# A change to a kernel

A Trainium2 kernel in raw Bass. Each change is traced through the code before it is run; then its result is given, and at the end why.

## The inputs

From the reference program:

~~~python
D_MODEL = 1024
BATCH = 1
SEQ = 256
DEPTH = 1
GRID_W = 64
CTX_LEN = 256
EPS = 1e-6
POS_BASE = 10000.0
N_MOD = 6
GLA_HEADS = 4
GLA_DK = 64
GLA_DV = 128
GLA_RANK = 16
GLA_GATE_NORM = 16.0
GLA_CHUNK = 64
GLA_QK_W = GLA_HEADS * GLA_DK
GLA_V_W = GLA_HEADS * GLA_DV
HY_WIDTH = D_MODEL - GLA_V_W
HY_ORDER = 2
HY_BANDS = 16
HY_EMB = 2 * HY_BANDS + 1
HY_HIDDEN = 64
HY_SHORT = 3
HY_MIN_DECAY = math.log(1e-2) / 1.5
HY_MAX_DECAY = math.log(1e-2) / 0.3
HY_FILTER_SCALE = 0.02
PROJ_SPLITS = (GLA_QK_W, 2 * GLA_QK_W, 2 * GLA_QK_W + GLA_V_W, 2 * GLA_QK_W + 2 * GLA_V_W,
               2 * GLA_QK_W + 2 * GLA_V_W + GLA_RANK, 2 * GLA_QK_W + 2 * GLA_V_W + 2 * GLA_RANK)
D_IN = 2 * GLA_QK_W + 2 * GLA_V_W + 2 * GLA_RANK + (HY_ORDER + 1) * HY_WIDTH
N_EXPERTS = 16
EC_FACTOR = 2
D_EXPERT = 1024
DEPTH_2 = 2
HEAD_DIM = 64
MLA_HEADS = 8
MLA_Q_RANK = 256
MLA_KV_RANK = 128
MLA_NOPE = 64
MLA_ROPE = 32
MLA_V = 64
DSA_HEADS = 4
IDX_HEADS = 8
IDX_DIM = 32
DIL_HEADS = 4
def setup_inputs(seed=0):
    out = dict(first_inputs(seed))
    for name, value in second_inputs(seed + 1).items():
        if name != "x":
            out[name + "_2"] = value
    return out
def setup_inputs(seed=0):
    import zlib
    import numpy as np
    out = dict(_drawn_inputs(seed))
    spreads = {}
    factors = {'c_ctx': 3.165,
     'norm_mix_g': 3.926,
     'gla_ba_f': 4.954,
     'gla_ba_b': 5.014,
     'gla_norm_g': 6.502,
     'hy_conv_b': 3.17,
     'hy_freq': 5.948,
     'norm_ffn_g': 4.985,
     'mla_q_norm_2': 8.0,
     'mla_kv_norm_2': 6.723,
     'router_group_b_2': 8.0,
     'router_expert_b_2': 8.0}
    for name, (base, spread) in spreads.items():
        noise = np.random.default_rng([zlib.crc32(name.encode()), seed]).standard_normal(out[name].shape)
        drawn = base * np.exp(spread * noise) if base else spread * noise
        out[name] = jnp.asarray(drawn.astype(out[name].dtype))
    for name, factor in factors.items():
        out[name] = (out[name] * factor).astype(out[name].dtype)
    return out
~~~

## The kernel

This version passes the check below. Parts that the changes do not touch are left out, as marked.

~~~python
import contextlib
import numpy as np
import concourse.bass as bass
from concourse import mybir
F32 = mybir.dt.float32
I32 = mybir.dt.int32
ALU = mybir.AluOpType
ACT = mybir.ActivationFunctionType
AX = mybir.AxisListType
NS = 6
NM = 3
N_MIX = 12 + 3 + 3 + 2
N_BLOCKS = N_MIX + 96 + 2 * (1 + 1 + 1 + 2 + 3 + 2 + 48)
SLOT = 4096
TWO_PI = 2.0 * np.pi
RND = 12582912.0
PI_CLAMP = 3.1415925
NEG = -1e30
LOWEST = -3e38
ALPHA = float((2.0 * 2) ** 0.25)
COLS = 53200
def columns(items):
    at, out = 0, {}
    for name, n in items:
        out[name] = (at, n)
        at += n
    return out, at
# ... lines 28 to 34 stand in the diff
])
P2, P2N = columns([
# ... lines 37 to 42 left out
COST = dict(ada=4, hy=8, ht=2, sp=8, ut=2, cv=16, ic=4, q=8, k=8, v=16, g=8, csum=8, xsum=8, a=8, b=20, kt=14, st=20, qk=16, scr=4, o=8, osum=10,
            kx=8, cq=16, ckv=8, cqsum=2, kvsum=1, kpe=2, vm=2, qa=4, km=2, qb=2, ca=16, cb=2, kir=2, vc=13, bkr=1, ix=1, tk=2,
# ... lines 45 to 112 left out
    out, last = {}, [None] * n
# ... lines 114 to 117 left out
RAW = in_turn(MIX2, ("qa", "ca", "da"), 3)
TMP = in_turn(MIX2, ("qb", "cb", "db"), 2)
RELU = in_turn(MIX2, ("ix",), 2)
PROB = in_turn(MIX2, ("sc",), 3)
TURNED = in_turn(MIX2, ("tr",), 2)
YE_SLOT, MT_SLOT = 7, 8
SLOTS = [0, 1, 2, 3] * 2 + [0, 1, 2] * 4 + [4, 5, 6, YE_SLOT, 0, 1, 2, MT_SLOT] + [4, 5, 6, 0, 1, 2] * 14 + [4, 5, 6, 0] \
# ... lines 125 to 133 left out
        self.count, self.latest, self.stage = {}, {}, "hy"
# ... lines 135 to 140 left out
        now = (self.sem(name), self.count[name])
# ... lines 142 to 148 left out
    def land(self, name, *key):
        return self._up(name, key, 16)[0], 16
    def note(self, engine, *key):
        self.value[key] = self.latest[engine]
    def now(self, engine):
        return self.latest[engine]
    def at(self, *key):
        if self.counting and key not in self.value:
            return None, 1
        return self.value[key]
# ... lines 159 to 162 left out
    reciprocal = tensor_reduce = memset = max = match_replace = bn_stats = bn_aggr = copy_predicated = tensor_tensor_scan = _any
# ... lines 164 to 170 left out
        self.of = {}
        self.start()
    def start(self):
        self.i, self.last, self.held = 0, [None] * 8, {}
    def take(self, *key):
        while self.i % 8 in self.held.values():
            self.i += 1
        b = self.i % 8
        self.i += 1
        before, self.last[b], self.of[key] = self.last[b], key, b
        return b, before
    def hold(self, *key):
        self.held[key] = self.of[key]
    def release(self, *key):
        del self.held[key]
# ... lines 186 to 190 left out
        self.A, self.top = A, 0
    def at(self, off, *dims):
        n = int(np.prod(dims))
        assert off + n <= COLS, (off, n)
        ap = self.A[:, off:off + n]
        if len(dims) == 1:
            return ap
        ls = "abcd"[:len(dims)]
        return ap.rearrange(f"p ({' '.join(ls)}) -> p {' '.join(ls)}", **dict(zip(ls, dims)))
    def take(self, *dims):
        self.top += int(np.prod(dims))
        return self.at(self.top - int(np.prod(dims)), *dims)
def bc(ap, shape):
    return ap.to_broadcast(shape)
# ... lines 205 to 207 left out
def program(nc, ring_d, n_blocks, p1_d, p2_d, pf_d, xT_d, cT_d, pos_d, out_d):
    order, slot_read = [], []
    with contextlib.ExitStack() as ctx:
        A = ctx.enter_context(nc.sbuf_tensor("A", [128, COLS], F32))
        PS = ctx.enter_context(nc.psum_tensor("PS", [128, 8, 512], F32))
        sig = Signals(nc, ctx)
        up, land, at, now, note = sig.up, sig.land, sig.at, sig.now, sig.note
        banks = Banks()
        def bank(*key):
            return PS[:, banks.of[key], :]
# ... lines 218 to 225 stand in the diff
        o1 = mem.top
        take(P1N)
        ARENA, ARENA2 = mem.top, o1 + P1["c2"][0]
        EPS6, EPS5 = STAT[:, 60:61], STAT[:, 61:62]
        def p1(name, *dims):
            off, n = P1[name]
            return V(o1 + off, *(dims or (n,)))
        def p2(name, *dims):
# ... lines 234 to 236 left out
        mem.top = NM * SLOT
# ... lines 238 to 242 left out
        mem.top = ARENA
# ... lines 244 to 254 left out
        mem.top = f0
# ... lines 256 to 258 left out
        SP = take(2, 4, 2, 128)
        SC = take(2, 2, 128)
# ... lines 261 to 271 left out
        mem.top = ARENA
# ... lines 273 to 276 left out
        PVT = take(4, 256)
        YE = take(4, 1024)
# ... lines 279 to 284 left out
        BN1, MV1, MS1, RS1 = take(2, 4, 6), take(2, 2), take(2), take(2)
        ROUT = STAT[:, 40:56]
        RING += [YE.rearrange("p a b -> p (a b)"), V(Mo, SLOT)]
# ... lines 288 to 300 stand in the diff
        VC = take(2, 840)
        SCO, SC2, M8b = take(384), take(384), take(8)
        raws = [take(2, 256) for _ in range(3)]
        tmps = [take(2, 256) for _ in range(2)]
# ... lines 305 to 307 left out
        mem.top = (NS - 1) * SLOT
        PB = [take(3, 384) for _ in range(3)]
        KPR, KPT = take(256), take(256)
        assert mem.top <= NS * SLOT
# ... lines 312 to 319 stand in the diff
        XSo = mem.top
        XS2 = [take(8, 256) for _ in range(2)]
        YEo = mem.top
# ... lines 323 to 329 left out
        BN, MV, NR, SD, NMU = take(2, 4, 6), take(2, 2), take(4), take(2), take(4)
        RS, NMR, NM1 = NR[:, 0:2], NR[:, 2:4], NMU[:, 2:4]
# ... lines 332 to 337 left out
        GH, PEN, GE = [take(2, 4) for _ in range(3)]
        LM, LMR, E32 = [take(2, 32) for _ in range(3)]
        MX, MR, YB = take(2, 8), take(2, 8), take(2, 256)
# ... lines 341 to 347 stand in the diff
        rtw, rtb = p1("rtw", 2, 8, 36), p1("rtb", 2, 36)
        rsum = V(MODo, 2, 36)
# ... lines 350 to 378 left out
        def tensor(g):
            def full(*key):
                return up("pe", "full", *key)
            def fresh(*key, hold=False):
                b, before = banks.take(*key)
                if hold:
                    banks.hold(*key)
                if before:
                    g.wait_ge(*at(*before))
                return PS[:, b, :]
# ... lines 389 to 395 left out
            def group(out, pairs):
                for n, (l, r) in enumerate(pairs):
                    ins = g.matmul(out, l, r, start=n == 0, stop=n == len(pairs) - 1)
                return ins
            def turn(out, in_):
                k = in_.shape[0]
                return g.transpose(out, in_, ident[0:k, 0:k])
            def column_sum(src, nk, key, parts):
                ps = fresh(*key)
                for k in range(nk):
                    if k % (nk // len(parts)) == 0:
                        g.wait_ge(*at(*parts[k // (nk // len(parts))]))
                    ins = g.matmul(ps[:, 0:256], ONES, src[:, k, :], start=k == 0, stop=k == nk - 1)
                ins.then_inc(*full(*key))
            def across(key, w, c0, m, src):
                ps = fresh(*key)
                group(ps[0:m, 0:256], [(w[:, k, c0:c0 + m], src[:, k, :]) for k in range(8)]).then_inc(*full(*key))
# ... lines 413 to 672 left out
            def weights_turned(x):
# ... lines 674 to 677 left out
                ins.then_inc(*full("pvt", x))
# ... lines 679 to 684 left out
            g.wait_ge(*at("pos"))
            for ti in range(2):
# ... lines 687 to 692 stand in the diff
                        ps = fresh("gu", x, half, mat)
                        four_experts(ps, (("w_gate", "w_up")[mat], x, half), ("gu", x, half, mat),
# ... lines 695 to 697 left out
                    for j in range(4):
                        ins = turn(ps[:, j * 128:(j + 1) * 128], SIL[half][:, j * 128:(j + 1) * 128])
# ... lines 700 to 705 stand in the diff
                g.wait_ge(*at("hidt", x, 1))
# ... lines 707 to 729 stand in the diff
            def load(name, *key, n=SLOT):
                w, i = weights(*key, n=n)
# ... lines 732 to 743 stand in the diff
                    ins = group(ps[:, j * 256:(j + 1) * 256], [(w[:, k, c0 + j * 128:c0 + (j + 1) * 128], X[:, k, :]) for k in range(8)])
                ins.then_inc(*full(*key))
            def rotated(key, raw, matrix, m):
                ps = fresh(*key)
                g.wait_ge(*at("p2"))
# ... lines 749 to 916 left out
            def turned_rows(b):
                ps = fresh("xtt", l, b)
                g.wait_ge(*at("wo", l, b))
                for ti in range(2):
                    for j in range(2):
                        ins = turn(ps[:, ti * 256 + j * 128:ti * 256 + j * 128 + 128], X[:, 2 * b + j, ti * 128:(ti + 1) * 128])
                ins.then_inc(*full("xtt", l, b))
                for k in (2 * b, 2 * b + 1):
                    for ti in range(2):
                        ins = g.matmul(bank("lg", l)[:, ti * 36:(ti + 1) * 36], X[:, k, ti * 128:(ti + 1) * 128], rtw[:, l, k, :],
                                       start=k == 0 and ti == 0, stop=k == 7, skip_group_check=True)
                return ins
# ... lines 929 to 950 left out
        def experts_pe(g, l, weights, arrived, finished, group, turn, full):
            sig.stage = f"e{l}"
            state = dict(i=0)
            def high(*key):
                b = 4 + state["i"] % 4
                state["i"] += 1
                before, banks.last[b], banks.of[key] = banks.last[b], key, b
                if before:
                    g.wait_ge(*at(*before))
                return PS[:, b, :]
# ... lines 961 to 1044 left out
            for p in range(16 + 3):
# ... lines 1046 to 1061 left out
                if p % 4 == 3 and p < 16:
                    ps = high("pgt", l, p // 4)
# ... lines 1064 to 1079 stand in the diff
            with g.If(g.value_load(FLG[0:1, 0:1].bitcast(I32)) > 0):
                sig.stage = f"x{l}"
# ... lines 1082 to 1104 left out
        def vector(v):
            def out(*key):
                return up("dve", *key)
            def settle():
                v.wait_ge(*now("dve"))
            def full(*key):
                v.wait_ge(*at("full", *key))
            def reduce_angle(x, k):
                v.tensor_scalar(k, x, float(1.0 / TWO_PI), RND, ALU.mult, ALU.add).then_inc(*out())
                settle()
                v.tensor_scalar(k, k, -RND, None, ALU.add).then_inc(*out())
                c1, c2 = 6.28125, float(np.float32(int((TWO_PI - 6.28125) * 2 ** 20) / 2 ** 20))
                for c in (c1, c2, float(TWO_PI - c1 - c2)):
                    settle()
                    v.scalar_tensor_tensor(out=x, in0=k, scalar=-c, in1=x, op0=ALU.mult, op1=ALU.add).then_inc(*out())
                settle()
                return v.tensor_scalar(x, x, PI_CLAMP, -PI_CLAMP, ALU.min, ALU.max)
            def scale_rows(dst, src, rstd, key, nk=8):
                v.reciprocal(rstd, rstd).then_inc(*out())
                settle()
                n = 2 if nk == 8 else 1
                for j in range(n):
                    k0, k1 = j * nk // n, (j + 1) * nk // n
                    v.tensor_tensor(dst[:, k0:k1, :], src[:, k0:k1, :], bc(rstd.rearrange("p (o t) -> p o t", o=1), [128, k1 - k0, 256]),
                                    ALU.mult).then_inc(*out(*key, j))
            def affine(dst, src, sc, bi, key):
                v.wait_ge(*at(*key, "n", 1))
                for k in range(4, 8):
                    ins = v.tensor_scalar(dst[:, k, :], src[:, k, :], sc[:, k:k + 1], bi[:, k:k + 1], ALU.mult, ALU.add)
                ins.then_inc(*out(*key, 1))
            def square(dst, src, *key):
                v.tensor_tensor(dst[:, 4:8, :], src[:, 4:8, :], src[:, 4:8, :], ALU.mult).then_inc(*out(*key))
# ... lines 1137 to 1373 left out
            v.tensor_tensor_scan(POS[0:16, :], bc(p1("one")[0:16, :], [16, 256]), SEL_[0:16, :], 0.0, ALU.mult, ALU.add).then_inc(*out())
# ... lines 1375 to 1394 left out
            settle()
            for ti in range(2):
# ... lines 1397 to 1402 stand in the diff
                    v.wait_ge(*at("gu", x, half, 0))
# ... lines 1404 to 1464 stand in the diff
                m, shape = src.shape[0], list(src.shape)
                sn, cs = [bc(TB[src_rows(src), tab, x, :].rearrange("p (o t) -> p o t", o=1), shape) for x in (1, 0)]
                v.tensor_tensor(tmp, ps, sn, ALU.mult).then_inc(*out(*key))
                v.tensor_tensor(dst, src, cs, ALU.mult).then_inc(*out())
# ... lines 1469 to 1472 left out
            def rotate_two(step, raw, m, dst, tab, done):
                v.wait_ge(*at("tables"))
# ... lines 1475 to 1606 left out
            def sums(b):
                full("xtt", l, b)
                for ti in range(2):
                    ins = v.bn_stats(BN[:, ti, b, :], bank("xtt", l, b)[:, ti * 256:(ti + 1) * 256])
                ins.then_inc(*out("bn", l, b))
# ... lines 1612 to 1689 left out
        def experts_dve(v, l, out, settle, full):
# ... lines 1691 to 1744 left out
                    v.tensor_copy(XGT[:, x, 512:1024], PS[:, 2 * (x % 2) + 1, :]).then_inc(*out("yg", l, x, 1))
# ... lines 1746 to 1751 left out
            for p in range(16 + 3):
# ... lines 1753 to 1766 left out
                if p >= 3:
# ... lines 1768 to 1773 stand in the diff
                                        ALU.is_gt).then_inc(*out())
                        v.tensor_scalar(GOG[:, ti, :], PSX[:, ti, 0:4], float(CAP) + 0.5, None, ALU.is_gt).then_inc(*out())
# ... lines 1776 to 1779 left out
                    v.tensor_reduce(out=S8[:, 13, 0:1], in_=GOV.rearrange("p t g e -> p (t g e)"), op=ALU.add, axis=AX.X, negate=False) \
# ... lines 1781 to 1791 stand in the diff
            with v.If(v.value_load(FLG[0:1, 0:1].bitcast(I32)) > 0):
                sig.stage = f"x{l}"
# ... lines 1794 to 1799 left out
                for e in range(32):
                    v.wait_ge(*at("full", "xgb", l, e))
                    v.tensor_copy(GB1, PS[:, 4, 0:256]).then_inc(*up("dve"))
                    v.wait_ge(*at("xsg", l, e))
                    v.tensor_tensor(XSG, XSG, PS[:, 6, :].rearrange("p (f t) -> p f t", f=2), ALU.mult).then_inc(*up("dve"))
# ... lines 1805 to 1812 left out
        def scalar(s):
            def out(*key):
                return up("act", *key)
            def settle():
                s.wait_ge(*now("act"))
            def full(*key):
                s.wait_ge(*at("full", *key))
            def square(dst, src, *key, n=4):
                s.activation(dst[:, 0:n, :], src[:, 0:n, :], ACT.Square, bias=0.0, scale=1.0).then_inc(*out(*key))
            def root(dst, key, nk=8, eps=EPS6):
                full(*key)
                s.activation(dst, bank(*key)[:, 0:256], ACT.Sqrt, bias=eps, scale=1.0 / (128 * nk)).then_inc(*out(*key))
            def affine(dst, src, sc, bi, key):
                s.wait_ge(*at(*key, "n", 0))
                for k in range(4):
                    ins = s.activation(dst[:, k, :], src[:, k, :], ACT.Identity, bias=bi[:, k:k + 1], scale=sc[:, k:k + 1])
                ins.then_inc(*out(*key, 0))
# ... lines 1830 to 1944 left out
            def normed(ti):
                s.activation(HT[:, ti, :], HT[:, ti, :], ACT.Copy, bias=0.0, scale=RS1[:, ti:ti + 1]).then_inc(*out("hn", ti))
            def slots(x):
                full("xs", x, 0)
                for d in range(4):
                    ins = s.activation(XS[:, d, x * 128:(x + 1) * 128], bank("xs", x, 0)[:, d * 128:(d + 1) * 128], ACT.Identity,
# ... lines 1951 to 1956 stand in the diff
            normed(0)
# ... lines 1958 to 1961 left out
            for x in range(4):
                for half in range(2):
# ... lines 1964 to 1975 stand in the diff
                s.activation(PVT[:, x, :], bank("pvt", x)[:, 0:256], ACT.Copy).then_inc(*out("pvt", x))
# ... lines 1977 to 2009 stand in the diff
                for x in ("pe", "dve"):
                    s.wait_ge(*(at("layer_end", l - 1, x) if l else at("moe_end", x)))
                full("kx", l)
                s.activation(KX, bank("kx", l)[:, 0:256], ACT.Copy).then_inc(*out("kx", l))
            def cq():
                full("cq", l)
                s.activation(CQ, bank("cq", l).rearrange("p (a b) -> p a b", a=2), ACT.Copy).then_inc(*out("cq", l))
            def ckv():
                full("ckv", l)
                s.activation(CKV[:, 0, :], bank("ckv", l)[:, 0:256], ACT.Copy).then_inc(*out("ckv", l))
# ... lines 2020 to 2086 left out
            def turned_rows(b):
                full("xtt", l, b)
                s.wait_ge(*at("bn", l, b))
                s.activation(XTT[:, :, b * 256:(b + 1) * 256], bank("xtt", l, b).rearrange("p (t c) -> p t c", t=2), ACT.Copy) \
                    .then_inc(*out("xtt", l, b))
# ... lines 2092 to 2104 left out
            s.activation(SEL2[:, :, 0:4], GH, ACT.Copy).then_inc(*out("sel2", l, 0))
# ... lines 2106 to 2110 left out
            ins.then_inc(*out("gexp", l))
            s.wait_ge(*at("psx", l))
# ... lines 2113 to 2119 stand in the diff
                if half == 0:
                    full("xgt", l, x, half)
                    s.activation(XGT[:, x, 0:512], bank("xgt", l, x, half), ACT.Copy).then_inc(*out("xgt", l, x, half))
            def expert_gather(u, part):
# ... lines 2124 to 2126 left out
                for j in range(2):
                    d = part * 4 + j
                    gain, bias = [p1(name)[:, 8 * l + d:8 * l + d + 1] for name in ("ln1g", "ln1b")]
                    ins = s.activation(XS2[u % 2][:, d, :], bank("xs2", l, u, part, 0)[:, j * 256:(j + 1) * 256], ACT.Identity, bias=bias, scale=gain)
                ins.then_inc(*out("xs2", l, u, part, 0))
            def normed_rows(j):
                s.wait_ge(*at("yn", l, j))
                for k in (2 * j, 2 * j + 1):
                    gain, bias = [p1(name)[:, 8 * l + k:8 * l + k + 1] for name in ("ln1g", "ln1b")]
# ... lines 2136 to 2195 left out
        def sync(q):
# ... lines 2197 to 2203 left out
            for i, (key, n) in enumerate(order):
                if i == 1:
                    q.dma_start(M, cT_d.rearrange("p (k t) -> p k t", k=8)).then_inc(*land("in3", "ctx"))
                elif i == 2:
                    for name, dst, sem in (("CB", CB, "in4"), ("CF", CF, "in11")):
                        c = PF[name][0]
                        q.dma_start(dst, pf_d[:, c:c + 1024].rearrange("p (a b) -> p a b", a=2)).then_inc(*land(sem, name))
                if block_before(i) is not None:
                    q.wait_ge(*at("read", block_before(i)))
# ... lines 2213 to 2220 left out
                        q.wait_ge(*at("ov", key[1], strand, u))
                x = SLOTS[i]
# ... lines 2223 to 2230 stand in the diff
            keys = [key for key, n in order]
            q.wait_ge(*at("flag", l))
            with q.If(q.value_load(FLG[0:1, 0:1].bitcast(I32)) > 0):
# ... lines 2234 to 2245 left out
        for engine in (tensor, vector, scalar, sync):
            engine(Counted())
        sig.counting = False
# ... lines 2249 to 2268 left out
def shape_constants():
# ... lines 2270 to 2297 left out
    UF, UB = same & (s <= c), same & (s >= c)
# ... lines 2299 to 2306 left out
    def rot(period, at, half, n=128):
# ... lines 2308 to 2322 left out
    def invcol(period, at, half, rd, n=128):
# ... lines 2324 to 2336 left out
def rows(a, at=0):
# ... lines 2338 to 2345 left out
        at = [slice(None)] * 2
        at[axis] = slice(x, x + y.shape[axis])
# ... lines 2348 to 2352 left out
        at, w = table[name]
        out[:, at:at + w] = a.reshape(128, w)
    return out
def layout(i, order):
    K = shape_constants()
    F = np.float32
# ... lines 2359 to 2405 left out
    one = np.ones((1, 1), F)
    cw = n["hy_conv_w"][0]
    rt = np.concatenate([tiles(np.concatenate([n["router_group_w_2"][l], n["router_expert_w_2"][l].transpose(1, 0, 2).reshape(1024, 32)], 1))
                         .reshape(128, 1, 288) for l in range(2)], 1)
    rtb = np.concatenate([n["router_group_b_2"], n["router_expert_b_2"].reshape(2, 32)], 1).reshape(1, 72)
    p1 = pack(P1, P1N, dict(
        ident=np.eye(128, dtype=F), one=np.ones((128, 1), F),
        c2=np.stack([vec(n["c"][0]), vec(n["c_ctx"])], 2), b_ada=vec(n["b_ada"][0]), g_mix=vec(n["norm_mix_g"][0]),
        g_ffn=vec(n["norm_ffn_g"][0]), g_fin=vec(n["norm_final_g"]), g_gla=vec(n["gla_norm_g"][0]),
        cw0=vec(cw[0]), cw1=vec(cw[1]), cw2=vec(cw[2]), cb=vec(n["hy_conv_b"][0]), hbias=vec(n["hy_bias"][0].reshape(-1)),
        hb1=rows(n["hy_b1"][0][:, None]), hb2=rows(n["hy_b2"][0][:, None]), hfreq=rows(n["hy_freq"][0][:, None]),
# ... lines 2417 to 2423 left out
        ln2g=vec(n["ln2_g_2"].reshape(-1)), ln2b=vec(n["ln2_b_2"].reshape(-1)),
# ... lines 2425 to 2428 left out
    p2 = pack(P2, P2N, dict(
        caus=K["caus"], dil=K["dil"], Rh=K["Rh"], Ri=K["Ri"], Rm=rows(K["Rm"]), rep96=rows(K["rep96"], 32),
        rep96r=rows(K["rep96r"], 32), rep128=rows(K["rep128"]), rep128r=rows(K["rep128r"]), tri=np.triu(np.ones((128, 128), F)),
    ))
# ... lines 2433 to 2453 left out
~~~

## The check

Each version is built for the chip and then run in the instruction-level simulator with its race detector on. The run must end, and the outputs must be finite and agree with the reference within bounds. A version can fail by a data race, a semaphore race, a deadlock, NaN or inf, wrong values, a read of memory that it has not written, or a refusal by the build. The simulator fills memory that was never written with NaN and refuses most reads of bytes that still belong to an earlier tile.

## Change 1, to the kernel above

~~~diff
--- before.py
+++ after.py
@@ -28,7 +28,7 @@
 P1, P1N = columns([
     ("ident", 128), ("one", 1), ("iota", 128), ("ln1g", 16), ("ln1b", 16),
     ("ln2g", 16), ("ln2b", 16), ("qn", 4), ("kvn", 2), ("inv", 3), ("rtw", 576), ("rtb", 72), ("iotn", 12),
-    ("c2", 16), ("b_ada", 48), ("g_mix", 8), ("g_ffn", 8), ("g_fin", 8),
+    ("g_fin", 8),    ("c2", 16), ("b_ada", 48), ("g_mix", 8), ("g_ffn", 8),
     ("g_gla", 1), ("cw0", 12), ("cw1", 12), ("cw2", 12), ("cb", 12), ("hbias", 8),
     ("hb1", 1), ("hb2", 1), ("hfreq", 1), ("w_rt", 128), ("w_ab", 392), ("wa", 256), ("aone", 1),
     ("w1", 64), ("w2", 64), ("zT", 256), ("UF", 128), ("UB", 128), ("sel2", 2),
@@ -218,8 +218,8 @@
         mem = Map(A)
         V, take = mem.at, mem.take
         RING = [take(SLOT) for _ in range(NS)]
-        X, H = [take(8, 256) for _ in range(2)]
-        Mo = mem.top
+        X, Ho = take(8, 256), mem.top
+        H, Mo = take(8, 256), mem.top
         M, T = [take(8, 256) for _ in range(2)]
         STAT, MODo = take(64), mem.top
         MOD, MA, ONES = take(48, 2), take(8, 8), take(128)
@@ -288,13 +288,12 @@
         w_rt = p1("w_rt", 8, 16)
         mem.top = ARENA2
         take(P2N)
-        TB = take(3, 2, 256)
         ARENA3 = mem.top
-        posi, posf, tk_ = V(ARENA3, 256).bitcast(I32), V(ARENA3 + 256, 256), V(ARENA3 + 512, 256)
-        KX = take(256)
-        CQ, CKV = take(2, 256), take(1, 256)
+        TB, CQ = V(Ho, 3, 2, 256), V(Ho + 1536, 2, 256)
+        posi, posf, tk_ = V(Mo, 256).bitcast(I32), V(Mo + 256, 256), V(Mo + 512, 256)
+        KX, CKV = take(256), take(1, 256)
         KI, BK = take(256), take(256)
-        QM, KM, O = H, M, T
+        QM, KM, O = take(8, 256), M, T
         VM = take(2, 512)
         QB, QI = take(2, 256), take(2, 256)
         QKC = take(12, 256)
@@ -312,8 +311,9 @@
         wi = VC[:, :, 832:840]
         OUT_ROW = dict(mla=0, sel=4, dil=6)
         mem.top = ARENA3
-        XTT = H.rearrange("p (a b) c -> p a (b c)", a=2)
-        XGT = V(NS * SLOT + 4096, 4, 1024)
+        XTTo = mem.top
+        XTT, R = take(2, 1024), V(XTTo, 8, 256)
+        XGT, RN = V(Mo, 4, 1024), V(Mo, 2, 1024)
         PGo = mem.top
         PG = take(2, 4, 128)
         PGT = take(4, 256)
@@ -341,7 +341,6 @@
         S8 = take(16, 2)
         SG = [take(256) for _ in range(2)]
         HD = [take(2, 128) for _ in range(2)]
-        R = H
         XW, XD = V(XSo, SLOT), V(YEo, 2048)
         XSG, XHD = V(PGo, 2, 256), V(PGo + 512, 2, 256)
         GOf = GO.rearrange("p t g e -> p t (g e)")
@@ -687,6 +686,20 @@
                 ins = turn(ps[:, ti * 16:(ti + 1) * 16], POS[0:16, ti * 128:(ti + 1) * 128])
             ins.then_inc(*full("post"))
             slots(0)
+            def combine(x, b):
+                ps = fresh("ex", x, b)
+                g.wait_ge(*at("ye", x, b // 2))
+                g.wait_ge(*at("pvt", x))
+                for j in range(2):
+                    ins = g.matmul(ps[:, j * 256:(j + 1) * 256], YE[:, x, (2 * b + j) * 128:(2 * b + j + 1) * 128], PVT[:, x, :], start=True, stop=True)
+                ins.then_inc(*full("ex", x, b))
+            def squares(b):
+                g.wait_ge(*at("fsq", b))
+                for k in (2 * b, 2 * b + 1):
+                    for ti in range(2):
+                        ins = g.matmul(bank("fsum")[:, ti:ti + 1], T[:, k, ti * 128:(ti + 1) * 128], p1("one"),
+                                       start=k == 0 and ti == 0, stop=k == 7, skip_group_check=True)
+                return ins
             for x in range(4):
                 for half in range(2):
                     for mat in range(2):
@@ -700,6 +713,9 @@
                     ins.then_inc(*full("hidt", x, half))
                     if x < 2:
                         routing_sums(x, half)
+                    if x and half == 0:
+                        for b in range(4):
+                            combine(x - 1, b)
                 if x < 3:
                     slots(x + 1)
                 weights_turned(x)
@@ -707,23 +723,66 @@
                 for half in range(2):
                     ps = fresh("ye", x, half)
                     four_experts(ps, ("w_down", x, half), ("ye", x, half), lambda kk, e: HIDT[:, kk, 32 * e:32 * e + 32])
-            g.wait_ge(*at("ye", 3, 1))
-            for d in range(8):
-                ps = fresh("ex", d)
-                group(ps[:, 0:256], [(YE[:, x, d * 128:(d + 1) * 128], PVT[:, x, :]) for x in range(4)]).then_inc(*full("ex", d))
-            column_sum(T, 8, ("fsum",), (("fsq", 0), ("fsq", 1)))
+                    if x == 3 and half == 0:
+                        combine(3, 0)
+                        combine(3, 1)
+            fresh("fsum")
+            banks.hold("fsum")
+            combine(3, 2)
+            combine(3, 3)
+            for b in range(4):
+                ins = squares(b)
+            ins.then_inc(*full("fsum"))
+            banks.release("fsum")
+            ps = fresh("fstd")
+            g.wait_ge(*at("frs"))
+            for ti in range(2):
+                ins = turn(ps[:, ti * 128:(ti + 1) * 128], bc(RS1[:, ti:ti + 1], [128, 128]))
+            ins.then_inc(*full("fstd"))
             note("pe", "moe_end", "pe")
             for l in range(2):
                 mixers_pe(g, l, fresh, weights, arrived, finished, group, turn, column_sum, across, full)
                 experts_pe(g, l, weights, arrived, finished, group, turn, full)
                 overflow_pe(g, l, group, turn)
-                sig.stage = f"m{l}"
-                banks.i = 0
-                norm_pe(g, R, ("ln2", l), fresh, column_sum, (("ffn", l, 7),))
+                sig.stage = f"n{l}"
+                banks.i = 4
+                norm_pe(g, l, fresh, turn, full)
                 note("pe", "layer_end", l, "pe")
-        def norm_pe(g, src, key, fresh, column_sum, parts):
-            column_sum(src, 8, (*key, "mean"), parts)
-            column_sum(T, 8, (*key, "var"), ((*key, "sq", 0), (*key, "sq", 1)))
+        def norm_pe(g, l, fresh, turn, full):
+            def last_group(b):
+                ps = fresh("ffn", l, 3, b)
+                group_share(g, l, 3, b, ps).then_inc(*full("ffn", l, 3, b))
+            def turned_rows(b):
+                ps = PS[:, b, :]
+                before, banks.last[b], banks.of["rt", l, b] = banks.last[b], ("rt", l, b), b
+                g.wait_ge(*at(*before))
+                g.wait_ge(*at("ffn", l, 3, b))
+                for ti in range(2):
+                    for j in range(2):
+                        ins = turn(ps[:, ti * 256 + j * 128:ti * 256 + j * 128 + 128], R[:, 2 * b + j, ti * 128:(ti + 1) * 128])
+                ins.then_inc(*full("rt", l, b))
+            for b in range(4):
+                last_group(b)
+                if b:
+                    turned_rows(b - 1)
+            turned_rows(3)
+            banks.i = 4
+            for b in range(4):
+                ps = fresh("rb", l, b)
+                for ti in range(2):
+                    g.wait_ge(*at("rn", l, b, ti))
+                for j in range(2):
+                    for ti in range(2):
+                        c = (2 * b + j) * 128
+                        ins = turn(ps[:, j * 256 + ti * 128:j * 256 + ti * 128 + 128], RN[:, ti, c:c + 128])
+                ins.then_inc(*full("rb", l, b))
+        def group_share(g, l, x, b, ps):
+            g.wait_ge(*at("yg", l, x, b // 2))
+            g.wait_ge(*at("pgt", l, x))
+            for j in range(2):
+                d = 2 * b + j
+                ins = g.matmul(ps[:, j * 256:(j + 1) * 256], XGT[:, x, d * 128:(d + 1) * 128], PGT[:, x, :], start=True, stop=True)
+            return ins
         def mixers_pe(g, l, fresh, weights, arrived, finished, group, turn, column_sum, across, full):
             sig.stage = f"m{l}"
             W = {}
@@ -732,12 +791,15 @@
                 arrived(i)
                 W[name] = w, i
             def x_ready():
-                g.wait_ge(*at("x", l, 0))
-                g.wait_ge(*at("x", l, 1))
+                g.wait_ge(*at("x", l, 6))
+                g.wait_ge(*at("x", l, 7))
             def kx():
                 load("A", "A", l)
-                x_ready()
-                across(("kx", l), W["A"][0].rearrange("p (k n) -> p k n", k=8), 384, 128, X)
+                ps, w = fresh("kx", l), W["A"][0].rearrange("p (k n) -> p k n", k=8)
+                for k in range(8):
+                    g.wait_ge(*at("x", l, k))
+                    ins = g.matmul(ps[:, 0:256], w[:, k, 384:512], X[:, k, :], start=k == 0, stop=k == 7)
+                ins.then_inc(*full("kx", l))
             def two(key, w, c0, src=None):
                 ps = fresh(*key)
                 for j in range(2):
@@ -1064,16 +1126,14 @@
                     for ti in range(2):
                         ins = turn(ps[:, ti * 128:(ti + 1) * 128], PG[:, ti, p // 4, :])
                     ins.then_inc(*full("pgt", l, p // 4))
+                if p in (10, 12, 16):
+                    x = (10, 12, 16).index(p)
+                    for b in range(4):
+                        group_share(g, l, x, b, high("ffn", l, x, b)).then_inc(*full("ffn", l, x, b))
                 if p == 5:
                     ps = high("flag", l)
                     g.wait_ge(*at("over", l))
                     g.matmul(ps[0:1, 0:1], S8[:, 13, 0:1], p1("one"), start=True, stop=True).then_inc(*full("flag", l))
-            g.wait_ge(*at("yg", l, 3, 0))
-            g.wait_ge(*at("yg", l, 3, 1))
-            g.wait_ge(*at("pgt", l, 3))
-            for d in range(8):
-                ps = high("ffn", l, d)
-                group(ps[:, 0:256], [(XGT[:, x, d * 128:(d + 1) * 128], PGT[:, x, :]) for x in range(4)]).then_inc(*full("ffn", l, d))
             note("pe", "e_end", l, "pe")
         def overflow_pe(g, l, group, turn):
             g.wait_ge(*at("flag", l))
@@ -1397,6 +1457,29 @@
                 ins = v.tensor_tensor(PV[:, ti, :, :], PM[:, ti, :, :], bc(AF[:, ti, :].rearrange("p (e o) -> p e o", o=1), [128, 16, 32]),
                                       ALU.mult)
             ins.then_inc(*out("pv"))
+            def combine(x, b):
+                full("ex", x, b)
+                for j in range(2):
+                    d = 2 * b + j
+                    ins = v.scalar_tensor_tensor(out=X[:, d, :], in0=bank("ex", x, b)[:, j * 256:(j + 1) * 256], scalar=MA[:, 7, d:d + 1],
+                                                 in1=X[:, d, :], op0=ALU.mult, op1=ALU.add)
+                ins.then_inc(*out("ex", x, b))
+            def angles(i):
+                if i == 0:
+                    v.wait_ge(*at("read", SLOTS.index(MT_SLOT)))
+                    v.wait_ge(*at("pos_in"))
+                    v.tensor_copy(posf, posi).then_inc(*out())
+                settle()
+                cs, sn = TB[:, i, 0, :], TB[:, i, 1, :]
+                v.tensor_scalar(sn, posf, p1("inv")[:, i:i + 1], None, ALU.mult).then_inc(*out())
+                settle()
+                reduce_angle(sn, tk_).then_inc(*out())
+                settle()
+                v.tensor_scalar(tk_, sn, float(np.pi / 2), float(-TWO_PI), ALU.is_gt, ALU.mult).then_inc(*out())
+                settle()
+                v.scalar_tensor_tensor(out=cs, in0=sn, scalar=float(np.pi / 2), in1=tk_, op0=ALU.add, op1=ALU.add).then_inc(*out())
+                settle()
+                v.tensor_scalar(cs, cs, PI_CLAMP, -PI_CLAMP, ALU.min, ALU.max).then_inc(*out("angle", i))
             for x in range(4):
                 for half in range(2):
                     full("gu", x, half, 1)
@@ -1404,61 +1487,81 @@
                     v.tensor_tensor(SIL[half], SIL[half], bank("gu", x, half, 1), ALU.mult).then_inc(*out("gu", x, half, 1))
                     if x < 2:
                         routing_sums(x, half)
+                    if x and half == 0:
+                        for b in range(4):
+                            combine(x - 1, b)
+                    if (x, half) in ((1, 1), (2, 0), (2, 1)):
+                        angles(2 * x + half - 3)
                 if x < 3:
                     slots(x + 1)
-            for d in range(8):
-                full("ex", d)
-                v.scalar_tensor_tensor(out=X[:, d, :], in0=bank("ex", d)[:, 0:256], scalar=MA[:, 7, d:d + 1], in1=X[:, d, :],
-                                       op0=ALU.mult, op1=ALU.add).then_inc(*out("ex", d))
-            settle()
-            square(T, X, "fsq", 1)
-            v.wait_ge(*at("fsum"))
-            scale_rows(X, X, T[:, 0, :], ("fin", "n"))
-            settle()
-            for k in range(8):
-                ins = v.tensor_scalar(X[:, k, :], X[:, k, :], p1("g_fin")[:, k:k + 1], None, ALU.mult)
-            ins.then_inc(*out("x", 0, 0))
-            note("dve", "x", 0, 1)
+            for b in range(4):
+                combine(3, b)
+            v.wait_ge(*at("fstd"))
+            v.reciprocal(RS1, MS1).then_inc(*out("frs"))
+            full("fstd")
+            rstd = bank("fstd")[:, 0:256]
+            for b in range(2):
+                rows = X[:, 2 * b:2 * b + 2, :]
+                v.wait_ge(*at("fg", b))
+                v.tensor_tensor(rows, rows, bc(rstd.rearrange("p (o t) -> p o t", o=1), [128, 2, 256]), ALU.mult).then_inc(*out("x", 0, 2 * b))
+                note("dve", "x", 0, 2 * b + 1)
+            for k in range(4, 8):
+                v.wait_ge(*at("fsq", k // 2))
+                v.scalar_tensor_tensor(out=X[:, k, :], in0=X[:, k, :], scalar=p1("g_fin")[:, k:k + 1], in1=rstd, op0=ALU.mult, op1=ALU.mult) \
+                    .then_inc(*out("x", 0, k))
+            note("dve", "fstd_read")
             note("dve", "moe_end", "dve")
             sig.stage = "m0"
-            v.wait_ge(*at("pos_in"))
-            v.wait_ge(*at("moe_end", "act"))
-            v.wait_ge(*at("moe_end", "pe"))
-            v.tensor_copy(posf, posi).then_inc(*out())
-            settle()
-            for i in range(3):
-                cs, sn = TB[:, i, 0, :], TB[:, i, 1, :]
-                if i:
-                    v.wait_ge(*now("dve"))
-                v.tensor_scalar(sn, posf, p1("inv")[:, i:i + 1], None, ALU.mult).then_inc(*out())
-                settle()
-                reduce_angle(sn, tk_).then_inc(*out())
-                settle()
-                v.tensor_scalar(tk_, sn, float(np.pi / 2), float(-TWO_PI), ALU.is_gt, ALU.mult).then_inc(*out())
-                settle()
-                v.scalar_tensor_tensor(out=cs, in0=sn, scalar=float(np.pi / 2), in1=tk_, op0=ALU.add, op1=ALU.add).then_inc(*out())
-                settle()
-                v.tensor_scalar(cs, cs, PI_CLAMP, -PI_CLAMP, ALU.min, ALU.max).then_inc(*out("angle", i))
             for l in range(2):
                 mixers_dve(v, l, out, settle, full, scale_rows, affine, square)
                 experts_dve(v, l, out, settle, full)
                 overflow_dve(v, l, settle)
-                sig.stage = f"m{l}"
-                norm_dve(v, R, X, ("ln2", l), ("x", l + 1), p1("ln2g")[:, 8 * l:8 * l + 8], p1("ln2b")[:, 8 * l:8 * l + 8],
-                         out, settle, full, scale_rows, affine, square)
+                sig.stage = f"n{l}"
+                norm_dve(v, l, out, settle, full)
                 note("dve", "layer_end", l, "dve")
-        def norm_dve(v, r, dst, key, done, gain, bias, out, settle, full, scale_rows, affine, square):
-            full(*key, "mean")
-            mean = bank(*key, "mean")[:, 0:256].rearrange("p (o t) -> p o t", o=1)
-            for j in range(2):
-                v.scalar_tensor_tensor(out=r[:, 4 * j:4 * j + 4, :], in0=bc(mean, [128, 4, 256]), scalar=-1.0 / 1024,
-                                       in1=r[:, 4 * j:4 * j + 4, :], op0=ALU.mult, op1=ALU.add) \
-                    .then_inc(*(out(*key, "c0") if j == 0 else out(*key, "mean")))
-            settle()
-            square(T, r, *key, "sq", 1)
-            v.wait_ge(*at(*key, "var"))
-            scale_rows(r, r, T[:, 0, :], (*done, "n"))
-            affine(dst, r, gain, bias, done)
+        def norm_dve(v, l, out, settle, full):
+            def sums(b):
+                full("rt", l, b)
+                for ti in range(2):
+                    ins = v.bn_stats(BN[:, ti, b, :], bank("rt", l, b)[:, ti * 256:(ti + 1) * 256])
+                ins.then_inc(*out())
+            for b in range(4):
+                add_share(v, l, 3, b, out, full)
+                if b:
+                    sums(b - 1)
+            sums(3)
+            settle()
+            for ti in range(2):
+                ins = v.bn_aggr(MV[:, ti, :], BN[:, ti, :, :])
+            ins.then_inc(*out("var2", l))
+            settle()
+            v.tensor_scalar(NMU[:, 0:2], MV[:, :, 0], -1.0, None, ALU.mult).then_inc(*out())
+            v.wait_ge(*at("sd2", l))
+            v.reciprocal(RS, SD).then_inc(*out())
+            settle()
+            v.tensor_tensor(NMR, NMU[:, 0:2], RS, ALU.mult).then_inc(*out("nmr2", l))
+            settle()
+            for b in range(4):
+                v.tensor_scalar(RN[:, 1, b * 256:(b + 1) * 256], bank("rt", l, b)[:, 256:512], RS[:, 1:2], NMR[:, 1:2], ALU.mult, ALU.add) \
+                    .then_inc(*out("rn", l, b, 1))
+                if b:
+                    turned_back(b - 1, v, l, out, full)
+            turned_back(3, v, l, out, full)
+        def turned_back(b, v, l, out, full):
+            k = 2 * b + 1
+            gain, bias = [p1(name)[:, 8 * l + k:8 * l + k + 1] for name in ("ln2g", "ln2b")]
+            full("rb", l, b)
+            v.tensor_scalar(X[:, k, :], bank("rb", l, b)[:, 256:512], gain, bias, ALU.mult, ALU.add).then_inc(*out("x", l + 1, k))
+            note("dve", "rt", l, b)
+            note("dve", "rb", l, b)
+        def add_share(v, l, x, b, out, full):
+            full("ffn", l, x, b)
+            rows, share = R[:, 2 * b:2 * b + 2, :], bank("ffn", l, x, b).rearrange("p (a t) -> p a t", a=2)
+            if x:
+                ins = v.tensor_tensor(rows, rows, share, ALU.add)
+            else:
+                ins = v.scalar_tensor_tensor(out=rows, in0=X[:, 2 * b:2 * b + 2, :], scalar=ALPHA, in1=share, op0=ALU.mult, op1=ALU.add)
+            ins.then_inc(*out("ffn", l, x, b))
         def mixers_dve(v, l, out, settle, full, scale_rows, affine, square):
             sig.stage = f"m{l}"
             def rotate(dst, src, tmp, ps, tab, *key):
@@ -1768,6 +1871,12 @@
                     group_sum(p - 3)
                 if 0 <= p - 2 < 16:
                     down(p - 2)
+                if p in (10, 12, 16):
+                    x = (10, 12, 16).index(p)
+                    if x == 0:
+                        v.wait_ge(*at("y", l))
+                    for b in range(4):
+                        add_share(v, l, x, b, out, full)
                 if p == 5:
                     for ti in range(2):
                         v.tensor_scalar(GOV[:, ti, :, :], PSX[:, ti, 4:36].rearrange("p (g e) -> p g e", g=4), float(CAPX) + 0.5, None,
@@ -1781,11 +1890,6 @@
                         .then_inc(*out("over", l))
                     full("flag", l)
                     v.tensor_copy(FLG[0:1, :].bitcast(I32), bank("flag", l)[0:1, 0:1]).then_inc(*out("flag", l))
-            v.wait_ge(*at("y", l))
-            for d in range(8):
-                full("ffn", l, d)
-                v.scalar_tensor_tensor(out=R[:, d, :], in0=X[:, d, :], scalar=ALPHA, in1=bank("ffn", l, d)[:, 0:256],
-                                       op0=ALU.mult, op1=ALU.add).then_inc(*out("ffn", l, d))
             note("dve", "e_end", l, "dve")
         def overflow_dve(v, l, settle):
             v.wait_ge(*at("flag", l))
@@ -1951,6 +2055,11 @@
                                        bias=MA[:, 5, d:d + 1], scale=MA[:, 4, d:d + 1])
                 ins.then_inc(*out("xs", x, 0))
             settle()
+            def sines(i):
+                s.wait_ge(*at("angle", i))
+                s.activation(TB[:, i, :, :], TB[:, i, :, :], ACT.Sin, bias=0.0, scale=1.0).then_inc(*out("table", i))
+                if i == 2:
+                    note("act", "tables")
             s.activation(STAT[:, 62:63], EPS5, ACT.Exp, bias=0.0, scale=1.0).then_inc(*out())
             s.wait_ge(*at("rs"))
             settle()
@@ -1964,12 +2073,17 @@
                     full("gu", x, half, 0)
                     if x:
                         full("hidt", x - 1, half)
+                    if (x, half) == (1, 0):
+                        s.wait_ge(*at("read", SLOTS.index(MT_SLOT)))
+                        s.dma_start(posi, bass.AP(tensor=pos_d.tensor, offset=pos_d.offset, ap=[[0, 128], [1, 256]])).then_inc(*land("in9", "pos_in"))
                     s.activation(SIL[half], bank("gu", x, half, 0), ACT.Silu, bias=0.0, scale=1.0).then_inc(*out("gu", x, half, 0))
                     full("hidt", x, half)
                     if x:
                         full("ye", x - 1, 1)
                     s.activation(HIDT[:, half * 4:half * 4 + 4, :], bank("hidt", x, half).rearrange("p (j s) -> p j s", j=4), ACT.Copy) \
                         .then_inc(*out("hidt", x, half))
+                    if (x, half) in ((1, 1), (2, 0), (2, 1)):
+                        sines(2 * x + half - 3)
                 if x < 3:
                     slots(x + 1)
                 full("pvt", x)
@@ -1977,33 +2091,47 @@
                 for half in range(2):
                     full("ye", x, half)
                     s.activation(YE[:, x, half * 512:(half + 1) * 512], bank("ye", x, half), ACT.Copy).then_inc(*out("ye", x, half))
-            s.wait_ge(*at("ex", 7))
-            square(T, X, "fsq", 0)
-            root(T[:, 0, :], ("fsum",))
+                    if x == 3 and half == 0:
+                        s.dma_start(V(ARENA2, P2N), p2_d).then_inc(*land("in8", "p2"))
+            settle()
+            s.activation(STAT[:, 62:63], EPS5, ACT.Sqrt, bias=0.0, scale=1.0).then_inc(*out())
+            for b in range(4):
+                rows = slice(2 * b, 2 * b + 2)
+                s.wait_ge(*at("ex", 3, b))
+                s.activation(T[:, rows, :], X[:, rows, :], ACT.Square, bias=0.0, scale=1.0).then_inc(*out("fsq", b))
+                if b < 2:
+                    settle()
+                    for k in (2 * b, 2 * b + 1):
+                        ins = s.activation(X[:, k, :], X[:, k, :], ACT.Copy, bias=0.0, scale=p1("g_fin")[:, k:k + 1])
+                    ins.then_inc(*out("fg", b))
+            full("fsum")
+            s.activation(MS1, bank("fsum")[:, 0:2], ACT.Sqrt, bias=EPS6, scale=1.0 / 1024).then_inc(*out("fsum"))
+            note("act", "fstd")
             note("act", "moe_end", "act")
-            sig.stage = "m0"
-            s.wait_ge(*at("moe_end", "pe"))
-            s.wait_ge(*at("moe_end", "dve"))
-            s.dma_start(V(ARENA2, P2N), p2_d).then_inc(*land("in8", "p2"))
-            s.dma_start(posi, bass.AP(tensor=pos_d.tensor, offset=pos_d.offset, ap=[[0, 128], [1, 256]])).then_inc(*land("in9", "pos_in"))
-            for i in range(3):
-                s.wait_ge(*at("angle", i))
-                s.activation(TB[:, i, 0, :], TB[:, i, 0, :], ACT.Sin, bias=0.0, scale=1.0).then_inc(*out())
-                s.activation(TB[:, i, 1, :], TB[:, i, 1, :], ACT.Sin, bias=0.0, scale=1.0).then_inc(*out("table", i))
-            note("act", "tables")
             for l in range(2):
                 mixers_act(s, l, out, settle, full, square, root, affine)
                 experts_act(s, l, out, full)
                 overflow_act(s, l)
-                sig.stage = f"m{l}"
-                norm_act(s, R, X, ("ln2", l), ("x", l + 1), p1("ln2g")[:, 8 * l:8 * l + 8], p1("ln2b")[:, 8 * l:8 * l + 8],
-                         square, root, affine)
+                sig.stage = f"n{l}"
+                norm_act(s, l, out, settle, full)
                 note("act", "layer_end", l, "act")
-        def norm_act(s, r, dst, key, done, gain, bias, square, root, affine):
-            s.wait_ge(*at(*key, "c0"))
-            square(T, r, *key, "sq", 0)
-            root(T[:, 0, :], (*key, "var"), eps=EPS5)
-            affine(dst, r, gain, bias, done)
+        def norm_act(s, l, out, settle, full):
+            s.wait_ge(*at("silu_table", l))
+            s.activation(STAT[:, 62:63], EPS5, ACT.Sqrt, bias=0.0, scale=1.0).then_inc(*out())
+            s.wait_ge(*at("var2", l))
+            s.activation(SD, MV[:, :, 1], ACT.Sqrt, bias=EPS5, scale=1.0).then_inc(*out("sd2", l))
+            s.wait_ge(*at("nmr2", l))
+            for b in range(4):
+                s.activation(RN[:, 0, b * 256:(b + 1) * 256], bank("rt", l, b)[:, 0:256], ACT.Identity, bias=NMR[:, 0:1], scale=RS[:, 0:1]) \
+                    .then_inc(*out("rn", l, b, 0))
+                if b:
+                    turned_back_act(b - 1, s, l, out, full)
+            turned_back_act(3, s, l, out, full)
+        def turned_back_act(b, s, l, out, full):
+            k = 2 * b
+            gain, bias = [p1(name)[:, 8 * l + k:8 * l + k + 1] for name in ("ln2g", "ln2b")]
+            full("rb", l, b)
+            s.activation(X[:, k, :], bank("rb", l, b)[:, 0:256], ACT.Identity, bias=bias, scale=gain).then_inc(*out("x", l + 1, k))
         def mixers_act(s, l, out, settle, full, square, root, affine):
             sig.stage = f"m{l}"
             def kx():
@@ -2113,7 +2241,7 @@
             for ti in range(2):
                 ins = s.activation(POSG[:, ti, :, 0:8], PSX[:, ti, 4:36].rearrange("p (g e) -> p g e", g=4), ACT.Copy)
             ins.then_inc(*out("posg", l))
-            s.activation(STAT[:, 62:63], EPS5, ACT.Silu, bias=0.0, scale=1.0).then_inc(*out())
+            s.activation(STAT[:, 62:63], EPS5, ACT.Silu, bias=0.0, scale=1.0).then_inc(*out("silu_table", l))
         def experts_act(s, l, out, full):
             sig.stage = f"e{l}"
             def group_gather(x, half):
@@ -2223,8 +2351,8 @@
                 q.dma_start(RING[x][:, 0:n], ring_d[i, :, 0:n]).then_inc(*land(f"ring{x}", "landed", i))
                 if key[0] == "dn" and key[2] == 30:
                     overflow_sync(q, key[1])
-            for x in range(2):
-                q.wait_ge(*at("x", 2, x))
+            for k in range(8):
+                q.wait_ge(*at("x", 2, k))
             q.dma_start(out_d.rearrange("p (k t) -> p k t", k=8), X).then_inc(*land("out", "out"))
             q.wait_ge(*at("out"))
         def overflow_sync(q, l):
~~~

### Trace

1. The hunks, in order.
   - P1: `g_fin` moves in front of `c2`; total unchanged.
   - Map: `Ho` names the start of H. TB and CQ move into H, `posi/posf/tk_` into M. QM gets its own 2048 columns. XTT and R share 2048 columns at ARENA3. XGT and RN start at `Mo`.
   - PE: expert combine per x (`ex, x, b`), sums of squares into two `fsum` columns, `fstd`, a new `norm_pe` (`ffn l 3 b`, `rt`, `rb`), `group_share`, x waits per k.
   - PE experts and DVE experts: shares at p = 10, 12, 16; the tail is removed.
   - DVE: `combine`, `angles`, final norm, `norm_dve`, `turned_back`, `add_share`.
   - ACT: `sines`, earlier DMAs for pos and p2, squares, `norm_act`, the name `silu_table`.
   - Sync: eight x waits before the output DMA.

2. `g_fin`. ARENA2 is `o1 + P1["c2"][0]`, so the p2 DMA overwrites c2 and everything after it. That DMA now starts at x=3, half=0, before `g_fin` is read. With `g_fin` in front of c2, its eight columns stay outside the target. `inv`, `one` and `iota` are in front too. The remaining P1 names after c2 belong to earlier stages. If P2N is longer than that tail, the DMA reaches ARENA; the first arena tiles there are left out.

3. XGT address. RING takes 6·4096, X 2048 and H 2048, so Mo = NS*SLOT+4096, the old XGT address. RN covers XGT groups 0 and 1. RN is written after `nmr2`, which follows `var2`, every `rt` and every `ffn l 3 b`. PE matmuls of groups 0 and 1 were earlier. Closed.

4. H: TB takes 1536 columns and CQ 512, together 2048. QM, XTT and R no longer sit there, so TB survives into layer 1. Is H still read at x=1, half=1, when `angles(0)` writes it? The gathers use HT, whose allocation is left out. Its separation from H is not shown.

5. M during the first MoE. `SLOTS.index(8)` is 8+12+7 = 27, the expert stage starts at block 20, so it is that stage's eighth block. ACT waits for `read` of 27 before the pos DMA at x=1, and DVE waits for `pos_in`. T is squared only after that. Block 27 is the only printed use of slot 8 before this. Closed.

6. Combine order. At x=1, half=0, PE waits for `ye 0 0/1` and `pvt 0`, which ACT issues at the end of x=0. DVE reads `gu 1 0 1`, then `ex 0 b`; PE has issued both. At x=3, `combine(3,0)` and `(3,1)` need only ye half 0, columns 0..511, which are d=0..3. The last two need half 1. No cycle. MA is ready long before.

7. Angles and sines. ACT waits for `angle 0` after `hidt 1 1`; DVE gives it after `gu 1 1 1`, with `pos_in` issued by ACT at (1,0). No cycle.

8. `fsum`. The bank is held while `combine(3,2)` and `(3,3)` take other banks. Start is set only on k=0, ti=0. It clears the bits of the bank, so column 1's first matmul overwrites and later ones add. The Trainium skill's PSUM page gives that rule. ACT reads after `full("fsum")`.

9. `fstd`. ACT notes the key `fstd` after MS1, before PE fills the bank and before DVE reads it. Could PE reuse the bank early? The kx matmuls wait for `x 0 k`, k=0..7, and the last `x 0 7` follows DVE's last read of the bank. kx takes a different bank. Any PE work after kx is safe; the lines in which kx is first called are left out. The input of the turn is RS1[t] broadcast, so out[p,t] = RS1[t], as needed.

10. Final norm. For b=0,1 ACT squares X, settles, scales X by g_fin, then `fg` lets DVE multiply. For k≥4 DVE waits for `fsq 2` or `fsq 3` before overwriting X. Both products are X·g·rstd. Each instruction has at most one PSUM input.

11. R over XTT. DVE writes R at p=10. Are gathers from XTT finished? DVE waits for `y` there, and the placement of `group_gather(3)` is left out. Group 0's sum is ready at p=6 through `group_sum(p - 3)`, so p=10 leaves time, but does not prove the order. Groups 1 and 2 are summed at p=10 and p=14, with shares at 12 and 16. pgt comes at p=3, 7, 11. No count is short.

12. Shares into R. x=0 forms ALPHA·X + share, x=1 and 2 add, x=3 adds in the norm. Overflow work lies between; XSG and XHD end at PGo+1024, where PGT begins, and XW ends where the two XS2 buffers end. PGT[:,3] and XGT[:,3] survive the printed overlays. DVE's reread of R is ordered through bank reuse: PE waits for a previous bank key before the next share.

13. Norm tail. `rt b` lies in bank b, `rb b` in bank 4+b. For b=0 ACT reads `bank("rt", l, 0)[:, 0:256]` after `nmr2`, and DVE reads columns 256:512 of the same bank after settling on `nmr2`. Nothing orders these two. The same holds for the two halves of `rb`. They are reads of disjoint bytes, so no value depends on their order and this is no memory-order race. The skill's PSUM page warns that ScalarE and VectorE reads in one bank and quadrant can collide on the chip and return wrong data. Whether the simulator's detector counts read against read is not shown, so this stays an open risk.

14. Bank release. `rt b` is noted by DVE after `turned_back(b)`. That waits for `full rb b`, which PE gave only after `rn b 0` from ACT, so ACT's read is covered. For `rb b` only DVE is noted, but the next layer's kx uses bank 0 and waits for all eight `x`, ACT's even ones included. The output DMA waits for all eight as well. Closed.

15. Statistics. bn_aggr follows settle; SD waits for `var2`, RS for `sd2`, NMR for a settle. STAT column 62 waits for `silu_table`. Later ACT writes to it follow `nmr2`, which implies `sd2`, incremented after the dummy Sqrt on the same FIFO engine. Closed.

16. Space. QM's 2048 replaces TB's 1536 and CQ's 512. In the experts' map the base falls 1536 and XTT adds 2048, a growth of 512 columns. The total cannot be formed from the printed lines.

17. Weighing. No printed line yields a wrong value, missing wait or cycle. The riskiest new access is the paired read of one `rt` or `rb` bank by ACT and DVE, a possible bank conflict. It is read against read on disjoint columns, and reuse is closed by `g.wait_ge(*at("x", l, k))`. Next come R over XTT at p=10 and TB over H, both resting partly on left-out lines. The forecast is a narrow pass, with a bank conflict or data race as the likeliest failure.

Verdict before the run: it passes the check (chance of passing: 60 in 100).

### Result

The version failed with a data race.

~~~text
PsumBankConflict: PSUM bank conflict (core 0): Activation READ(PS) and the earlier DVE READ(PS) both use PSUM bank 0, partitions 0-31, and nothing orders them: the earlier instruction is DVE instruction #669 and engine Activation is only synchronized with DVE instructions through #668.
Prior Instruction I-12033 : DVE TensorScalarPtr wait:S[s_n0_dve]>=12 out=[dt.float32@A_set+29696:[[53200, 128], [1, 256]]] in=[dt.float32@PS_set+256:[[4096, 128], [1, 256]], dt.float32@A_set+49643:[[53200, 128], [1, 1]], dt.float32@A_set+49645:[[53200, 128], [1, 1]]] op0=AluOpType.mult reverse0=False op1=AluOpType.add reverse1=False apply_transpose=False is_tensor_scalar_addr=False is_scalar_tensor_tensor=False is_tensor_tensor_scan=False negate_second_output=False  update:S[s_n0_dve]++1
Current Instruction I-14408 : ACT Activation wait:S[s_n0_dve]>=12 out=[dt.float32@A_set+28672:[[53200, 128], [1, 256]]] in=[dt.float32@PS_set:[[4096, 128], [1, 256]], dt.float32@A_set+49644:[[53200, 128], [1, 1]], dt.float32@A_set+49642:[[53200, 128], [1, 1]], 0] func=ActivationFunctionType.Identity  update:S[s_n0_act]++1
~~~

## Trying a fix

Step 13 found this: the DVE read at `PS_set+256` and the ACT read at `PS_set`, both after `s_n0_dve` reached 12, are the paired `rt` reads in bank 0. DVE must wait for ACT's half of each bank; the `rb` pairs need the same cure.

~~~diff
--- before.py
+++ after.py
@@ -1543,4 +1543,5 @@
             settle()
             for b in range(4):
+                v.wait_ge(*at("rn", l, b, 0))
                 v.tensor_scalar(RN[:, 1, b * 256:(b + 1) * 256], bank("rt", l, b)[:, 256:512], RS[:, 1:2], NMR[:, 1:2], ALU.mult, ALU.add) \
                     .then_inc(*out("rn", l, b, 1))
@@ -1552,4 +1553,5 @@
             gain, bias = [p1(name)[:, 8 * l + k:8 * l + k + 1] for name in ("ln2g", "ln2b")]
             full("rb", l, b)
+            v.wait_ge(*at("x", l + 1, 2 * b))
             v.tensor_scalar(X[:, k, :], bank("rb", l, b)[:, 256:512], gain, bias, ALU.mult, ALU.add).then_inc(*out("x", l + 1, k))
             note("dve", "rt", l, b)
~~~

ACT now finishes its half of every `rt` and `rb` bank before DVE reads the other. ACT's `rn l b 0` never needs DVE's read of the same bank, and its `x` for b needs only `rb b`, already fed by both `rn` halves, so no cycle arises. No count or space changes, since only waits are added. A later fault, in layer 1 or in the left-out lines, may have been hidden; a pass is likely. Chance of passing: 82 in 100.

The patched version passed the check.

The run confirms that ordering ACT before DVE on the `rt` and `rb` halves cures the fault in the simulator; the patched version was not run on a chip. The `rb` wait was not tested alone. The two halves of one bank no longer overlap. "never needs DVE's read of the same bank" is false: `nmr2` follows DVE's `bn_stats` reads. "needs only `rb b`" omits ACT's own order, where `rn` of b+1 comes first for b below 3.

## Why change 1 failed

The deciding rule is in the PSUM page of the Trainium skill: two different engines may not access one bank × quadrant at once, reads against reads and disjoint columns included. Before the change each bank of this norm had one reader: DVE for `mean`, ACT for `var`.

A chip would be harmed if the reads overlap: the page measured ScalarE-read with VectorE-read raising `PSUM_COLLISION` on 20 of 20 executes, with mostly wrong data.

The trace in hindsight. Step 13 found the exact pair and the missing order, then went wrong with "They are reads of disjoint bytes, so no value depends on their order and this is no memory-order race." It took overlapping bytes as the measure and left open whether the detector counts read against read. The result reports the bank conflict as a data race, and the PSUM page that the step cited already counts such reads, with wrong data as the result.

Step 17 repeats the error. It says "No printed line yields a wrong value, missing wait or cycle" and sets against the pair's risk only the disjoint columns and `g.wait_ge(*at("x", l, k))`. That PE wait protects the bank's reuse, not the two readers from each other.

The recounted numbers of steps 3 and 5 hold: XGT at Mo and block 27. Step 11's group sums at p = 6, 10 and 14 fit the printed `group_sum(p - 3)` and four pairs of experts to a group; the body of `group_sum` is left out. The patched version changes neither R's placement over XTT in step 11 nor TB's over H in step 4, and it passed.

To carry over. When a change splits the evacuation of one PSUM bank between ScalarE and VectorE, check for a wait between the two engines by bank and quadrant. Disjoint columns, or both accesses being reads, do not excuse its absence.
